# A change to a kernel

A Trainium2 kernel in Tile for eight cores. Each change is traced through the code before it is run; then its result is given, and at the end why.

## The inputs

From the reference program:

~~~python
D_MODEL = 1024
BATCH = 1
SEQ = 512
DEPTH = 1
HG_WIDTH = D_MODEL // 2
HG_HEAD_DIM = 128
HG_HEADS = HG_WIDTH // HG_HEAD_DIM
ML_WIDTH = D_MODEL - HG_WIDTH
ML_V_DIM = 128
ML_HEADS = ML_WIDTH // ML_V_DIM
ML_QK_DIM = ML_V_DIM // 2
D_MIX = HG_WIDTH + ML_WIDTH
CONV_WIDTH = 4
D_FF = 2816
CHUNK = 64
EPS = 1e-6
SPLIT_SIZES = (HG_WIDTH, HG_WIDTH, HG_WIDTH, HG_WIDTH,
               ML_HEADS * ML_QK_DIM, ML_HEADS * ML_QK_DIM,
               ML_WIDTH, ML_WIDTH,
               ML_HEADS, ML_HEADS)
D_IN = 4 * HG_WIDTH + 2 * ML_HEADS * ML_QK_DIM + 2 * ML_WIDTH + 2 * ML_HEADS
kernel_name = "hymba_hgrn2_mlstm_macaron_sandwich"
_drawn_inputs = setup_float32
def setup_float32(seed: int = 0) -> dict:
    key = jax.random.key(0)
    ks = jax.random.split(key, 16)
    nrm = jax.random.normal
    gate_bias = jnp.concatenate([
        0.1 * nrm(ks[8], (DEPTH, ML_HEADS)),
        jnp.linspace(3.0, 6.0, ML_HEADS)[None, :] + 0.1 * nrm(ks[9], (DEPTH, ML_HEADS))], axis=-1)
    return {
        "x": nrm(ks[0], (BATCH, SEQ, D_MODEL), jnp.float32),
        "norm_pre": 1.0 + 0.05 * nrm(ks[1], (DEPTH, 3, D_MODEL)),
        "norm_post": 1.0 + 0.05 * nrm(ks[2], (DEPTH, 3, D_MODEL)),
        "ffn1_w_in": nrm(ks[3], (DEPTH, D_MODEL, 2 * D_FF)) * D_MODEL ** -0.5,
        "ffn1_w_out": nrm(ks[4], (DEPTH, D_FF, D_MODEL)) * D_FF ** -0.5,
        "w_mix_in": nrm(ks[5], (DEPTH, D_MODEL, D_IN)) * D_MODEL ** -0.5,
        "conv_w": nrm(ks[6], (DEPTH, CONV_WIDTH, 2 * ML_HEADS * ML_QK_DIM)) * CONV_WIDTH ** -0.5,
        "conv_b": 0.02 * nrm(ks[7], (DEPTH, 2 * ML_HEADS * ML_QK_DIM)),
        "mlstm_gate_bias": gate_bias,
        "hgrn_lb_logits": 0.5 * nrm(ks[10], (DEPTH + 1, HG_WIDTH)),
        "hgrn_norm": 1.0 + 0.05 * nrm(ks[11], (DEPTH, HG_WIDTH)),
        "mlstm_norm": 1.0 + 0.05 * nrm(ks[12], (DEPTH, ML_WIDTH)),
        "w_mix_out": nrm(ks[13], (DEPTH, D_MIX, D_MODEL)) * D_MIX ** -0.5,
        "ffn2_w_in": nrm(ks[14], (DEPTH, D_MODEL, 2 * D_FF)) * D_MODEL ** -0.5,
        "ffn2_w_out": nrm(ks[15], (DEPTH, D_FF, D_MODEL)) * D_FF ** -0.5,
    }
def setup_float32(seed=0):
    import zlib
    import numpy as np
    out = dict(_drawn_inputs(seed))
    spreads = {}
    factors = {'conv_b': 4.876}
    for name, (base, spread) in spreads.items():
        noise = np.random.default_rng([zlib.crc32(name.encode()), seed]).standard_normal(out[name].shape)
        drawn = base * np.exp(spread * noise) if base else spread * noise
        out[name] = __import__('jax').numpy.asarray(drawn.astype(out[name].dtype))
    for name, factor in factors.items():
        out[name] = (out[name] * factor).astype(out[name].dtype)
    return out
def setup_inputs():
    return {k: jnp.asarray(v).astype(jnp.bfloat16) for k, v in setup_float32(0).items()}
~~~

## The kernel

This version passes the check below. Parts that the changes do not touch are left out, as marked.

~~~python
import numpy as np
import ml_dtypes
from concourse import mybir
import concourse.bass as bass
BF = mybir.dt.bfloat16
F32 = mybir.dt.float32
AF = mybir.ActivationFunctionType
OP = mybir.AluOpType
GROUPS = [list(range(8))]
EPS = 1e-6
LB_FLOOR = float(np.exp(-10.0))
def input_shard_spec():
    allax = ("core_a", "core_b", "hbm")
    return {
        "ffn1_w_out": (None, allax, None),
        "ffn2_w_out": (None, allax, None),
    }
def const_table():
    p = np.arange(128)
    ident = np.eye(128)
    ones = np.ones((128, 128))
    bd64 = (p[:, None] // 64 == p[None, :] // 64)
    m16 = (p[:, None] // 16 == p[None, :] // 16) & (p[:, None] <= p[None, :])
    mc = p[:, None] <= p[None, :]
    vm = p[:, None] // 16 == np.arange(8)[None, :]
    t = np.concatenate([ident, ones, bd64, m16, mc, vm], axis=1)
    return t.astype(ml_dtypes.bfloat16)
ACT_SET = {AF.Silu: "S", AF.Tanh: "S", AF.Ln: "N", AF.Exp: "N"}
SET_NAME = {"S": "silu_and_others", "N": "natural_log_exp_and_others"}
BANKS = 7
SWITCH = 1283.0
SW_WAIT, SW_COST, HALF_BIAS = 1500.0, 6000.0, 5000.0
BIAS = {}
FILL = 0.7
class Bank:
    def __init__(self, shape, dt):
        self.shape, self.dt, self.real, self.ops, self.slot, self.left = shape, dt, None, [], None, 0
    def __getitem__(self, key):
        return Lazy(self, (("__getitem__", (key,), {}),))
class Lazy:
    def __init__(self, root, chain):
        self.root, self.chain = root, chain
    def _more(self, name, a, k):
        return Lazy(self.root, self.chain + ((name, a, k),))
    def __getitem__(self, key):
        return self._more("__getitem__", (key,), {})
    def rearrange(self, *a, **k):
        return self._more("rearrange", a, k)
    def unsqueeze(self, *a):
        return self._more("unsqueeze", a, {})
    def resolve(self):
        v = self.root.real
        for name, a, k in self.chain:
            v = getattr(v, name)(*a, **k)
        return v
def real(v):
    return v.resolve() if isinstance(v, Lazy) else v
def is_ap(v):
    return isinstance(v, (bass.AP, Lazy))
def width(v):
    n = 1
    for _, c in list(v.ap)[1:]:
        n *= c
    return n
def nbytes(dt):
    return 2 if dt == BF else 4
class Op:
    pass
class Recorder:
    def __init__(self):
        self.ops, self.acc, self.tag = [], {}, ("", 0)
    def add(self, eng, emit, outs, ins_, cost, kind="c", aset=None, disjoint=False, lat=0.0, name="", hold=None):
        o = Op()
        o.i, o.eng, o.emit, o.cost, o.kind, o.set, o.lat, o.name = len(self.ops), eng, emit, cost, kind, aset, lat, name
        o.pred, o.succ, o.banks, o.earliest, o.tag, o.alt = {}, [], [], 0.0, self.tag, None
        acc = []
        for v, w in [(x, False) for x in ins_] + [(x, True) for x in outs]:
# ... lines 78 to 87 left out
            for (q, qw, qr, qd) in self.acc.get(key, ()):
                if q is o or not (w or qw) or (disjoint and w and qw and qd):
                    continue
                if qr[0] < r[1] and r[0] < qr[1] and qr[2] < r[3] and r[2] < qr[3]:
                    o.pred[q] = True
            acc.append((key, (o, w, r, disjoint)))
        for key, a in acc:
# ... lines 95 to 99 left out
class Eng:
    def __init__(self, rec, eng, target):
        self.rec, self.eng, self.target = rec, eng, target
    def __getattr__(self, meth):
        def call(*a, disjoint=False, **k):
            outs = [k["out"]] if "out" in k else [a[0]]
            outs += [k["accum_out"]] if "accum_out" in k else []
            ins_ = [v for v in (a if "out" in k else a[1:]) if is_ap(v)]
            ins_ += [v for n, v in k.items() if n not in ("out", "accum_out") and is_ap(v)]
            ps = any(isinstance(v, Lazy) for v in ins_)
            aset = None
            if self.eng == "PE":
                src = k["rhs"] if meth == "matmul" else a[1]
                n = width(src) if not isinstance(src, Lazy) else 128
                if meth == "matmul" and nbytes(src.dtype) == 4:
                    n *= 4
                cost = max(26.0, 0.512 * n)
            else:
                n = width(outs[0])
                if self.eng == "ACT":
                    cost = (50.0 if ps else 92.0) + 0.84 * n
                    cost += 190.0 if "accum_out" in k else 0.0
                    for v in a:
                        aset = ACT_SET.get(v, aset) if isinstance(v, AF) else aset
                else:
                    f32 = ps or any(nbytes(v.dtype) == 4 for v in ins_ + outs if not isinstance(v, Lazy) and width(v) > 4)
                    if "scan" in meth:
                        cost = 60 + 2.1 * n
                    elif f32:
                        cost = 65 + 1.05 * n
                    elif meth in ("tensor_copy", "memset", "tensor_scalar", "tensor_scalar_mul"):
                        cost = 65 + 0.27 * n
                    else:
                        cost = 65 + (0.53 if meth != "scalar_tensor_tensor" else 1.05) * n
            fn = getattr(self.target, meth)
            def emit():
                return fn(*[real(v) for v in a], **{n_: real(v) for n_, v in k.items()})
            return self.rec.add(self.eng, emit, outs, ins_, cost, aset=aset, disjoint=disjoint, name=meth)
        return call
class Either:
    def __init__(self, rec, dve, act):
        self.rec, self.dve, self.act = rec, dve, act
    def copy(self, out, in_, **k):
        return self.both(lambda e: e.copy(out, in_, **k), lambda e: e.tensor_copy(out, in_, **k))
    def scale(self, out, in_, col):
        return self.both(lambda e: e.activation(out, in_, AF.Copy, scale=col), lambda e: e.tensor_scalar_mul(out, in_, col))
    def affine(self, out, in_, mul, add):
        return self.both(lambda e: e.activation(out, in_, AF.Identity, scale=mul, bias=add),
                         lambda e: e.tensor_scalar(out, in_, mul, add, op0=OP.mult, op1=OP.add))
    def both(self, on_act, on_dve):
        o = on_dve(self.dve)
        scratch = Recorder()
        self.act.rec = scratch
        a = on_act(self.act)
        self.act.rec = self.rec
        for b in a.banks:
            b.ops.remove(a)
        o.alt = {"DVE": (o.cost, o.emit), "ACT": (a.cost, a.emit)}
        return o
LAT = {("PE", "PE"): 0.0, ("ACT", "ACT"): 190.0, ("DVE", "DVE"): 125.0}
def latency(a, b):
    if a.eng == b.eng and a.kind == "c":
        return LAT.get((a.eng, b.eng), 0.0)
    if a.eng == "PE":
        return 200.0
    if a.kind == "c":
        return 700.0 if b.kind == "x" else 230.0
    return a.lat
def list_schedule(ops, bias):
    for o in reversed(ops):
        o.path = o.cost + max([latency(o, q) + q.path for q in o.succ], default=0.0)
    for o in ops:
        o.prio = 1e6 - o.i if o.kind == "l" else 1e7 + o.path if o.kind == "x" else o.path + bias.get(o.tag, HALF_BIAS * (1 - o.tag[1]))
    free = {"PE": 0.0, "ACT": SWITCH, "DVE": 0.0, "DMA": 0.0}
    aset = "N"
    banks, holder = [0.0] * BANKS, [None] * BANKS
    waits = {}
    for o in ops:
        o.np, o.ready, o.switch = len(o.pred), o.earliest, None
        for b in o.banks:
            if b.ops[0] is o:
                b.slot, b.left = None, len(b.ops)
                b.out = {q for m in b.ops if m.eng == "PE" for q in m.pred if b not in q.banks}
                b.out -= {q for q in b.out if any(m in q.pred for m in b.ops)}
                for q in b.out:
                    waits.setdefault(q, []).append(b)
                b.wait = len(b.out)
    avail = {e: [] for e in free}
    def enter(o):
        for e in o.alt or (o.eng,):
            avail[e].append(o)
    for o in ops:
        if o.np == 0:
            enter(o)
    for _ in range(len(ops)):
        best = None
        bank = min((banks[j] for j in range(BANKS) if holder[j] is None), default=None)
        for e, lst in avail.items():
            f = free[e]
            cands, s0 = [], None
            for o in lst:
                r = o.ready if o.ready > f else f
                if e == "PE":
                    for b in o.banks:
                        if b.slot is None:
                            if bank is None or b.wait:
                                r = None
                            elif bank > r:
                                r = bank
                            break
                    if r is None:
                        continue
                if s0 is None or r < s0:
                    s0 = r
                cands.append((r, o))
# ... lines 215 to 227 left out
            else:
                o = max((c[1] for c in cands if c[0] <= s0 + 1), key=lambda q: q.prio)
            best = (s0, e, o)
        assert best is not None, "no bank free"
        s, e, o = best
        for k in o.alt or (o.eng,):
            avail[k].remove(o)
        o.eng = e
        if o.alt:
            o.cost, o.emit = o.alt[e]
        if e == "ACT" and o.set is not None and o.set != aset:
            aset = o.switch = o.set
            s += SWITCH
        o.start, o.fin = s, s + o.cost
        free[e] = o.fin
        for b in o.banks:
            if b.slot is None:
                j = min((j for j in range(BANKS) if holder[j] is None), key=lambda j: banks[j])
                b.slot, holder[j] = j, b
            b.left -= 1
            if b.left == 0:
                holder[b.slot], banks[b.slot] = None, max(q.fin for q in b.ops) + 250
        for b in waits.get(o, ()):
            b.wait -= 1
        for q in o.succ:
            q.np -= 1
            q.ready = max(q.ready, o.fin + latency(o, q))
            if q.np == 0:
                enter(q)
    return max(o.fin for o in ops)
def bc(ap, shape):
    return ap.to_broadcast(shape)
def kernel(tc, ins, outs):
    nc = tc.nc
    out = outs[0]
    H2 = (0, 1)
    rec = Recorder()
    nv, na, nt = Eng(rec, "DVE", nc.vector), Eng(rec, "ACT", nc.scalar), Eng(rec, "PE", nc.tensor)
    ne = Either(rec, nv, na)
    with tc.sbuf_pool(name="sb", bufs=1) as sb, tc.psum_pool(name="ps", bufs=1) as psp:
        pool = {}
        def T(shape, dt, name, share=None):
            if share is None:
                return sb.tile(shape, dt, name=name)
            if share not in pool:
                pool[share] = sb.tile(shape, dt, name=share)
            return pool[share]
        def PS(shape=(128, 256), dt=F32):
            return Bank(shape, dt)
        def load(dst, src, run=512, q=None):
            size = width(dst) * dst.ap[0][1] * 2
            rate = 334.0 if run >= 512 else 175.0
            o = rec.add("DMA", lambda: (q or nc.sync).dma_start(out=dst, in_=src), [dst], [], max(380.0, size / rate), kind="l", lat=900.0)
            o.earliest = 5000.0
            return o
        def after(dma, inst):
            tc.add_manual_dep(dma.ins, inst.ins.name, mybir.DependencyInfo(mybir.DependencyClass.Sync, mybir.DependencyReason.DATA), reason="load order")
        def exchange(dst, src, cost, **pat):
            (kind, p), = pat.items()
            def emit(cc):
                inc = cc.remote_dma_broadcast_einops(dst[1], src, remote_sem=cc.sems[0], **pat)
                cc.wait_inc(cc.sems[0], inc or 16, acquire=[dst[0]])
            o = rec.add("DMA", emit, [dst[0]], [src], cost, kind="x", lat=1000.0)
            o.shared = dst[0]
            return o
        def first(q, dst, src, t):
            q.dma_start(out=dst, in_=src)
            rec.add("DMA", lambda: None, [dst], [], 10.0, kind="l", lat=900.0).earliest = t
        cst = T([128, 648], BF, "cst")
        tab = nc.inline_tensor(const_table(), name="ctab")
# ... lines 298 to 313 left out
        vm = cst[:, 640:648]
# ... lines 315 to 342 left out
        def load_cols(name, parts):
            n = sum(c for _, c in parts)
            t = T([128, 8, n], BF, name)
            o = 0
            for off, c in parts:
                load(t[:, :, o:o + c], wm[:, :, bass.ds(off, c)], run=max(2 * c, 64))
                o += c
            return t
# ... lines 351 to 353 left out
        w_qk = load_cols("w_qk", [(head * 64 + 2048, 64), (head * 64 + 2304, 64)])
        w_v = load_cols("w_v", [(pid * 64 + 1024, 64), (pid * 64 + 2560, 64)])
        w_go = load_cols("w_go", [(pid * 64 + 1536, 64), (pid * 64 + 3072, 64)])
        wmo = T([128, 8, 1024], BF, "wmo")
        wmod = ins["w_mix_out"][0]
        for r in range(0, 8, 2):
            for b in range(2):
                load(wmo[64 * b:64 * b + 64, r:r + 2, :], wmod[512 * b + 64 * r:512 * b + 64 * r + 128, :].rearrange("(r p) c -> p r c", p=64))
        rmask = T([128, 16, 16], F32, "rmask")
        nv.memset(rmask[:], 1.0)
        nv.memset(rmask[:, :, 0:1], 0.0)
        onesf = T([128, 1], F32, "onesf")
        nv.memset(onesf[:], 1.0)
        eps = T([128, 1], F32, "eps")
        nv.memset(eps[:], EPS)
        half = T([128, 1], F32, "half")
        nv.memset(half[:], 0.5)
        qkp = [T([128, 259], BF, f"qkp{h}") for h in H2]
        nv.memset(qkp[0][:, 0:3], 0.0)
        x0s = []
        pxs = []
        for h in H2:
            x0 = T([128, 8, 32], BF, f"x0_{h}")
            px = PS((128, 8, 64), BF)
            pxs.append((x0, px))
        px = pxs[0][1]
        for k in range(8):
            nt.transpose(px[:, k, :], xin[:, 128 * k:128 * k + 128], ident[0:64, 0:64])
        for h in H2:
            nv.tensor_copy(pxs[h][0][:], px[:, :, 32 * h:32 * h + 32])
            x0s.append(pxs[h][0])
        pr = PS((128, 48), BF)
        nt.transpose(pr[:], rows[:], ident[0:48, 0:48])
        cols = T([128, 48], F32, "cols")
        nv.tensor_copy(cols[:], pr[:])
# ... lines 389 to 394 left out
        def rstd(ss, shape, n, nm):
            v = T(shape, F32, nm + "v")
            na.activation(v[:], ss, AF.Ln, scale=1.0 / n, bias=eps[:])
            o = T(shape, BF, nm + "o")
            na.activation(o[:], v[:], AF.Exp, scale=-0.5)
            return o[:]
        def step(f):
            def run(h, *a):
                was, rec.tag = rec.tag, (f.__name__, h)
                r = f(h, *a)
                rec.tag = was
                return r
            return run
        def newton(ss, shape, n, nm):
            V = nv
# ... lines 410 to 421 left out
            return yf
        def colsum(sq, n_k):
            p = PS((128, 32))
            for k in range(n_k):
                nt.matmul(p[:], lhsT=ones, rhs=sq[:, k, :], start=(k == 0), stop=(k == n_k - 1))
            return p
# ... lines 428 to 458 left out
        def pre_a(h, a, x):
            nm = f"pre{a}{h}"
            sq = T([128, 8, 32], BF, nm + "sq")
            na.activation(sq[:], x[:], AF.Square)
            xg = T([128, 8, 32], BF, nm + "xg")
            nv.tensor_tensor(xg[:], x[:], bc(gpre[a].unsqueeze(2), [128, 8, 32]), op=OP.mult)
            st[h]["sq"], st[h]["xg"] = sq, xg
        @step
        def pre_b(h, a):
            nm = f"pre{a}{h}"
            p = colsum(st[h]["sq"], 8)
            r = (newton if nm[:-1] in ("post0", "pre1") else rstd)(p[:], [128, 32], 1024, nm)
            y = T([128, 8, 32], BF, nm + "y")
            st[h]["ytrig"] = nv.tensor_mul(y[:], st[h]["xg"][:], bc(r.unsqueeze(1), [128, 8, 32]))
            ag = T([128, 8, 256], BF, nm + "ag", share=f"ag{h}{a % 2}")
            exchange((ag[:], ag[:]), y[:].rearrange("p k t -> p (k t)"), 1500.0, repeat="R p f -> S p R f")
            st[h]["xn"] = ag[:].rearrange("p r (k t) -> p r k t", k=8)
        @step
        def post_a(h, a, p):
            nm = f"post{a}{h}"
            sq = T([128, 8, 32], BF, nm + "sq")
            na.activation(sq[:], p, AF.Square)
            fg = T([128, 8, 32], BF, nm + "fg")
            nv.tensor_mul(fg[:], p, bc(gpost[a].unsqueeze(2), [128, 8, 32]))
            st[h]["osq"], st[h]["ofg"] = sq, fg
# ... lines 484 to 520 left out
        def fout(h, n, lo, hi):
# ... lines 522 to 525 left out
            for oc in range(lo, hi):
                p = PS()
                for m in range(3):
                    mm = 128 if m < 2 else 96
                    nt.matmul(p[:], lhsT=wo[0:mm, m, 128 * oc:128 * oc + 128], rhs=hh[0:mm, m, :],
                                     start=(m == 0), stop=(m == 2))
                src = p[:].rearrange("p (r t) -> p r t", r=8)
                ne.copy(part[:, :, oc, :], src, disjoint=True)
        @step
        def rs(h, n):
            part = st[h]["part"]
            rv = T([128, 8, 8, 32], BF, f"f{n}{h}rv", share=f"rv{h}")
            exchange((rv[:], rv[:].rearrange("p r k t -> p r (k t)")), part[:].rearrange("p r k t -> p r (k t)"), 1500.0, rearrange="R p S f -> S p R f")
            st[h]["rv"] = rv
        @step
        def rsum(h):
            p = PS((128, 8, 32))
            for s in range(8):
                nt.matmul(p[:], lhsT=ident, rhs=st[h]["rv"][:, s, :, :], start=(s == 0), stop=(s == 7))
            return p[:]
        start(0)
# ... lines 547 to 550 left out
        pr2 = PS((128, 8), BF)
        nt.transpose(pr2[:], rows2[:], ident[0:8, 0:8])
        mcol = T([128, 8], F32, "mcol")
        nv.tensor_copy(mcol[:], pr2[:])
        convw, convb, mixg = mcol[:, 2:6], mcol[:, 6:7], mcol[:, 7:8]
        lbt = T([128, 4], F32, "lbt")
        nv.tensor_sub(lbt[:, 0:1], mcol[:, 0:1], mcol[:, 1:2])
        na.activation(lbt[:, 0:1], lbt[:, 0:1], AF.Tanh, scale=0.5)
        nv.tensor_scalar(lbt[:, 1:2], lbt[:, 0:1], 0.5, 0.5, op0=OP.mult, op1=OP.add)
        nv.tensor_scalar_max(lbt[:, 1:2], lbt[:, 1:2], LB_FLOOR)
        nv.tensor_scalar(lbt[:, 2:3], lbt[:, 1:2], -0.5, 0.5, op0=OP.mult, op1=OP.add)
        nv.tensor_add(lbt[:, 3:4], lbt[:, 1:2], lbt[:, 2:3])
        nc2 = T([128, 1], F32, "nc2")
        nv.tensor_scalar_mul(nc2[:], lbt[:, 2:3], -1.0)
        c2, c1 = lbt[:, 2:3], lbt[:, 3:4]
        gbp = PS((128, 2))
        nt.matmul(gbp[:], lhsT=ones[0:1, :], rhs=gbr[:], start=True, stop=True)
        gb = T([128, 2], F32, "gb")
        nv.tensor_copy(gb[:], gbp[:])
        dg = T([128, 4, 128], BF, "dg")
        for j in range(4):
            ne.scale(dg[:, j, :], ident, convw[:, j:j + 1])
        wgr = T([128, 8, 2, 128], BF, "wgr")
        nv.tensor_copy(wgr[:], bc(w_gt[:].unsqueeze(3), [128, 8, 2, 128]))
        fout(0, 1, 0, 8)
        rs(0, 1)
        fin(1, 1, 0)
        fin(1, 1, 1)
        post_a(0, 0, rsum(0))
        fin(1, 1, 2, 0)
        x1a = post_b(0, 0, x0s[0])
        pre_a(0, 1, x1a)
# ... lines 583 to 588 left out
        def proj(h, w, lo=0, hi=128):
            p = PS()
            xn = st[h]["xn"]
            for k in range(8):
                nt.matmul(p[:], lhsT=w[:, k, lo:hi], rhs=xn[:, :, k, :], start=(k == 0), stop=(k == 7))
            return p
        mx = [dict(), dict()]
        @step
        def p_hf(h):
            d = mx[h]
            p = proj(h, w_hf)
            th = d["th"] = T([128, 256], F32, f"th{h}")
            na.activation(th[:], p[:], AF.Tanh, scale=0.5)
            kk = d["kk"] = T([128, 256], BF, f"kk{h}")
            ne.affine(kk[:], th[:], nc2[:], c2)
        @step
        def p_gf(h):
            d = mx[h]
            p = proj(h, wgr[:, :, 1, :])
            ab = d["ab"] = T([128, 256], F32, f"ab{h}")
            na.activation(ab[:], p[:], AF.Abs, bias=gb[:, 1:2])
            na.activation(ab[:], ab[:], AF.Tanh, scale=0.5)
            mn = d["mn"] = T([128, 256], F32, f"mn{h}")
            nv.tensor_scalar(mn[:], p[:], gb[:, 1:2], 0.0, op0=OP.add, op1=OP.min)
        @step
        def p_hq(h):
            d = mx[h]
            p = proj(h, w_hq)
            qs = d["qs"] = T([128, 256], BF, f"qs{h}")
            na.activation(qs[:], p[:], AF.Silu)
        @step
        def p_qk(h):
            p = proj(h, w_qk)
            ne.copy(qkp[h][:, 3:259], p[:])
            if h == 0:
                nv.tensor_copy(qkp[1][:, 0:3], qkp[0][:, 256:259])
        @step
        def p_gi(h):
            d = mx[h]
            p = proj(h, wgr[:, :, 0, :])
            gi = d["gi"] = T([128, 256], F32, f"gi{h}")
            na.activation(gi[:], p[:], AF.Identity, bias=gb[:, 0:1])
        @step
        def p_v(h):
            d = mx[h]
            p = proj(h, w_v)
            vT = d["vT"] = T([128, 256], BF, f"vT{h}")
            ne.copy(vT[:], p[:])
        @step
        def conv(h):
            d = mx[h]
            pc = PS()
            for j in range(4):
                nt.matmul(pc[:], lhsT=dg[:, j, :], rhs=qkp[h][:, j:j + 256], start=(j == 0), stop=(j == 3))
            mq = d["mq"] = T([64, 256], BF, f"mq{h}")
            mk = d["mk"] = T([64, 256], BF, f"mk{h}")
            na.activation(mq[:], pc[0:64, :], AF.Silu, bias=convb[0:64])
            na.activation(mk[:], pc[64:128, :], AF.Silu, bias=convb[64:128])
        @step
        def vtr(h):
            d = mx[h]
            pv = PS((128, 2, 128), BF)
            for j in H2:
                nt.transpose(pv[:, j, :], d["vT"][:, 128 * j:128 * j + 128], ident)
            vv = d["vv"] = T([128, 2, 128], BF, f"vv{h}")
            ne.copy(vv[:], pv[:])
            vbd = d["vbd"] = T([128, 2, 64, 8], BF, f"vbd{h}")
            for j in H2:
                nv.tensor_tensor(vbd[:, j], bc(vv[:, j, 0:64].unsqueeze(2), [128, 64, 8]),
                                        bc(vm.unsqueeze(1), [128, 64, 8]), op=OP.mult)
        @step
        def p_go(h):
            d = mx[h]
            p = proj(h, w_go)
            gs = d["gs"] = T([128, 256], BF, f"gs{h}")
            na.activation(gs[:], p[:], AF.Tanh, scale=0.5)
            ne.affine(gs[:], gs[:], 0.5, half[:])
            nv.tensor_mul(gs[0:64], gs[0:64], p[0:64, :])
        @step
        def logs(h):
            d = mx[h]
            lf = T([128, 256], F32, f"lf{h}", share=f"lf{h}")
            na.activation(lf[:], d["th"][:], AF.Ln, scale=c2, bias=c1)
            ls = T([128, 256], F32, f"ls{h}", share=f"ls{h}")
            na.activation(ls[:], d["ab"][:], AF.Ln, scale=0.5, bias=half[:])
            P = d["P"] = T([128, 16, 16], F32, f"P{h}")
            nv.tensor_tensor_scan(P[:].rearrange("p a b -> p (a b)"), rmask[:].rearrange("p a b -> p (a b)"), lf[:],
                                         0.0, op0=OP.mult, op1=OP.add)
            D = d["D"] = T([128, 16, 16], F32, f"D{h}")
            nv.tensor_sub(D[:], P[:], bc(P[:, :, 7:8], [128, 16, 16]))
            A = d["A"] = T([128, 17], F32, f"A{h}")
            nv.tensor_add(A[:, 0:15], D[:, 0:15, 15], P[:, 1:16, 7])
            nv.tensor_copy(A[:, 15:16], D[:, 15, 15:16])
            nv.tensor_copy(A[:, 16:17], P[:, 0, 7:8])
            Az0 = d["Az0"] = T([128, 16], F32, f"Az0{h}")
            nv.memset(Az0[:, 0:1], -1.0e4)
            nv.tensor_copy(Az0[:, 1:16], A[:, 1:16])
            Bc = d["B"] = T([128, 256], F32, f"B{h}")
            nv.tensor_tensor_scan(Bc[:], d["mn"][:], ls[:], 0.0 if h == 0 else mx[0]["B"][:, 255:256], op0=OP.add, op1=OP.add)
            u = d["u"] = T([128, 256], F32, f"u{h}")
            nv.tensor_sub(u[:], d["gi"][:], Bc[:])
            M = d["M"] = T([128, 256], F32, f"M{h}")
            nv.tensor_tensor_scan(M[:], u[:], u[:], 0.0 if h == 0 else mx[0]["M"][:, 255:256], op0=OP.max, op1=OP.max)
        @step
        def hexp(h):
            d = mx[h]
            Df = d["D"][:].rearrange("p a b -> p (a b)")
            ek = T([128, 256], BF, f"ek{h}")
            eq = T([128, 256], BF, f"eq{h}")
            Ae = d["Ae"] = T([128, 17], F32, f"Ae{h}")
            na.activation(ek[:], Df, AF.Exp, scale=-1.0)
            na.activation(eq[:], Df, AF.Exp)
            na.activation(Ae[:], d["A"][:], AF.Exp)
# ... lines 702 to 705 left out
            ka = d["ka"] = T([128, 16, 16], BF, f"ka{h}")
            nv.tensor_mul(ka[:], kd[:].rearrange("p (a b) -> p a b", b=16), bc(Ae[:, 0:16].unsqueeze(2), [128, 16, 16]))
            Az = d["Az"] = T([128, 32, 16], F32, f"Az{h}")
            na.activation(Az[:], bc(d["Az0"][:].unsqueeze(1), [128, 32, 16]), AF.Exp)
            if h == 1:
                d0 = d["d0"] = T([128, 128], BF, "d0")
                ne.scale(d0[:], ident, Ae[:, 0:1])
                T16 = d["T16"] = T([128, 64], BF, "T16")
                ne.scale(T16[:], mx[0]["S"][:, 15, :], Ae[:, 16:17])
        @step
        def hmm1(h):
            d = mx[h]
            psc = PS((128, 2, 128))
            for j in H2:
                nt.matmul(psc[:, j, :], lhsT=d["kd"][:, 128 * j:128 * j + 128], rhs=d["qd"][:, 128 * j:128 * j + 128],
                                 start=True, stop=True)
            PT = d["PT"] = T([128, 2, 128], BF, f"PT{h}")
            nv.tensor_mul(PT[:], psc[:], bc(m16.unsqueeze(1), [128, 2, 128]))
            pkt = PS((128, 2, 128), BF)
            for j in H2:
                nt.transpose(pkt[:, j, :], d["ka"][:, 8 * j:8 * j + 8, :].rearrange("p a b -> p (a b)"), ident)
            kt = d["kt"] = T([128, 2, 128], BF, f"kt{h}")
            ne.copy(kt[:], pkt[:])
        @step
        def hmm2(h):
            d = mx[h]
            S = d["S"] = T([128, 16, 64], BF, f"S{h}")
            Sv = T([128, 1024], BF, f"Sv{h}", share=f"junk{h}")[:].rearrange("p (v i) -> p v i", i=16)
            for q in H2:
                pu = PS((128, 32, 16))
                for j in H2:
                    nt.matmul(pu[:, :, 8 * j:8 * j + 8], lhsT=d["kt"][:, j, :], rhs=d["vbd"][:, j, 32 * q:32 * q + 32, :],
                                     start=True, stop=(h == 0 or j == 1), skip_group_check=True)
                    if h == 1 and j == 0:
                        nt.matmul(pu[:, :, 0], lhsT=d["d0"][:], rhs=d["T16"][:, 32 * q:32 * q + 32],
                                         start=False, stop=True, skip_group_check=True)
                nv.tensor_tensor_scan(Sv[:, 32 * q:32 * q + 32, :].rearrange("p v i -> p (v i)"),
                                             d["Az"][:].rearrange("p v i -> p (v i)"), pu[:].rearrange("p v i -> p (v i)"),
                                             0.0, op0=OP.mult, op1=OP.add)
                ne.copy(S[:, :, 32 * q:32 * q + 32].rearrange("p i v -> p v i"), Sv[:, 32 * q:32 * q + 32, :], disjoint=True)
        @step
        def mE(h):
            d = mx[h]
            M, u = d["M"], d["u"]
            puc = PS((128, 2))
            for j in H2:
                nt.matmul(puc[:, j:j + 1], lhsT=u[0:1, 128 * j:128 * j + 128], rhs=onesf[0:1, 0:1], start=True, stop=True)
            uc = T([128, 2], F32, f"uc{h}")
            ne.copy(uc[:], puc[:])
            E = T([128, 2, 128], F32, f"E{h}")
            for j in H2:
                nv.tensor_scalar(E[:, j, :], M[:, 128 * j:128 * j + 128], uc[:, j:j + 1], 0.0, op0=OP.subtract, op1=OP.max)
            Eb = T([128, 2, 128], BF, f"Eb{h}")
            na.activation(Eb[:], E[:], AF.Exp, scale=-1.0)
            Em = d["Em"] = T([128, 2, 128], BF, f"Em{h}")
            nv.tensor_tensor(Em[:], Eb[:], bc(mc.unsqueeze(1), [128, 2, 128]), op=OP.mult)
            Mend = M[:].rearrange("p (j t) -> p j t", t=128)[:, :, 127]
            prev = [None if h == 0 else mx[0]["M"][:, 255:256], M[:, 127:128]]
            wsd = T([128, 4], F32, f"wsd{h}")
            nv.tensor_sub(wsd[:, 0:2], uc[:], Mend)
            nv.memset(wsd[:, 2:3], 0.0)
            for j in H2:
                if prev[j] is not None:
                    nv.tensor_sub(wsd[:, 2 + j:3 + j], prev[j], Mend[:, j:j + 1])
            wse = d["wse"] = T([128, 4], F32, f"wse{h}")
            na.activation(wse[:], wsd[:], AF.Exp)
            qi = d["qi"] = T([64, 2, 128], BF, f"qi{h}")
            xe = T([64, 2, 128], BF, f"xe{h}")
            for j in H2:
                if prev[j] is not None:
                    na.activation(xe[:, j, :], M[0:64, 128 * j:128 * j + 128], AF.Exp, scale=-1.0, bias=prev[j][0:64])
                    nv.scalar_tensor_tensor(qi[:, j, :], d["mq"][:, 128 * j:128 * j + 128], 0.125, xe[:, j, :],
                                                   op0=OP.mult, op1=OP.mult)
            mm_ = T([128, 256], F32, f"mm{h}", share=f"ls{h}")
            nv.tensor_tensor(mm_[64:128], M[64:128], d["B"][64:128], op=OP.add)
            em = d["em"] = T([128, 256], F32, f"em{h}")
            na.activation(em[64:128], mm_[64:128], AF.Exp, scale=-1.0)
            wv = d["wv"] = T([128, 2, 128], BF, f"wv{h}")
            for j in H2:
                if 2 * h + j < 3:
                    ne.scale(wv[:, j, 0:64], d["vv"][:, j, 64:128], wse[:, j:j + 1])
                    ne.scale(wv[:, j, 64:128], ones[:, 0:64], wse[:, j:j + 1])
        @step
        def msc(h):
            d = mx[h]
            mk, mq = d["mk"], d["mq"]
            pmt = PS((128, 2, 64), BF)
            for j in H2:
                nt.transpose(pmt[:, j, :], mk[:, 128 * j:128 * j + 128], ident[0:64, 0:64])
            mkt = d["mkt"] = T([128, 2, 64], BF, f"mkt{h}")
            ne.copy(mkt[:], pmt[:])
            psm = PS((128, 2, 128))
            for j in H2:
                nt.matmul(psm[:, j, :], lhsT=mk[:, 128 * j:128 * j + 128], rhs=mq[:, 128 * j:128 * j + 128],
                                 start=True, stop=True)
            PM = d["PM"] = T([128, 2, 128], BF, f"PM{h}")
            nv.scalar_tensor_tensor(PM[:].rearrange("p a b -> p (a b)"), psm[:].rearrange("p a b -> p (a b)"), 0.125,
                                           d["Em"][:].rearrange("p a b -> p (a b)"), op0=OP.mult, op1=OP.mult)
        Cs = [None] * 4
        Cb = [None] * 4
        @step
        def mstate(h):
            d = mx[h]
            for j in H2:
                g = 2 * h + j
                if g == 3:
                    continue
                pU = PS((64, 128))
                nt.matmul(pU[:], lhsT=d["mkt"][:, j, :], rhs=d["wv"][:, j, :], start=True, stop=True)
                Cs[g] = T([64, 128], F32, f"Cs{g}")
                if g == 0:
                    ne.copy(Cs[g][:], pU[:])
                else:
                    nv.scalar_tensor_tensor(Cs[g][:], Cs[g - 1][:], d["wse"][0:64, 2 + j:3 + j], pU[:],
                                                   op0=OP.mult, op1=OP.add)
                Cb[g] = T([64, 128], BF, f"Cb{g}")
                nv.tensor_copy(Cb[g][:], Cs[g][:])
        @step
        def mout(h):
            d = mx[h]
            pn, pd = PS(), PS()
            for (p, num) in ((pd, False), (pn, True)):
                for j in H2:
                    g = 2 * h + j
                    lhs = d["vv"][:, j, 64:128] if num else ones[:, 0:64]
                    o = p[64:128, 128 * j:128 * j + 128]
                    nt.matmul(o, lhsT=lhs, rhs=d["PM"][:, j, :], start=True, stop=(g == 0))
                    if g:
                        cl = Cb[g - 1][:, 0:64] if num else Cb[g - 1][:, 64:128]
                        nt.matmul(o, lhsT=cl, rhs=d["qi"][:, j, :], start=False, stop=True)
            d["pn"], d["pd"] = pn, pd
        @step
        def mfin(h):
            d = mx[h]
            O = d["O"]
            dd = T([128, 256], F32, f"dd{h}", share=f"lf{h}")
            na.activation(dd[64:128], d["pd"][64:128, :], AF.Abs)
            nv.tensor_max(dd[64:128], dd[64:128], d["em"][64:128])
            na.activation(dd[64:128], dd[64:128], AF.Ln)
            na.activation(dd[64:128], dd[64:128], AF.Exp, scale=-1.0)
            nv.tensor_mul(O[64:128, :], d["pn"][64:128, :], dd[64:128])
        @step
        def hout(h):
            d = mx[h]
            O = d["O"] = T([128, 256], BF, f"O{h}")
            po = PS()
            for j in H2:
                nt.matmul(po[0:64, 128 * j:128 * j + 128], lhsT=d["vv"][:, j, 0:64], rhs=d["PT"][:, j, :],
                                 start=True, stop=False, skip_group_check=True)
                for i in range(8 * j, 8 * j + 8):
                    if i:
                        l = d["S"][:, i - 1, :]
                    elif h:
                        l = d["T16"][:]
                    else:
                        continue
                    nt.matmul(po[0:64, 16 * i:16 * i + 16], lhsT=l, rhs=d["qd"][:, 16 * i:16 * i + 16],
                                     start=False, stop=(i % 8 == 7), skip_group_check=True)
            ne.copy(O[0:64, :], po[0:64, :])
        @step
        def mixsend(h):
            d = mx[h]
            O = d["O"]
            sq = T([128, 256], BF, f"mixsq{h}")
            nv.tensor_mul(sq[:], O[:], O[:])
            pss = PS()
            nt.matmul(pss[:], lhsT=bd64, rhs=sq[:], start=True, stop=True)
            snd = T([128, 8, 2, 32], BF, f"snd{h}")
            nv.scalar_tensor_tensor(snd[:, :, 0, :], O[:].rearrange("p (r t) -> p r t", r=8), mixg,
                                           d["gs"][:].rearrange("p (r t) -> p r t", r=8), op0=OP.mult, op1=OP.mult)
            ne.copy(snd[:, :, 1, :], pss[:].rearrange("p (r t) -> p r t", r=8))
            rv = d["rv"] = T([128, 8, 2, 32], BF, f"mrv{h}")
            exchange((rv[:], rv[:].rearrange("p r a t -> p r (a t)")), snd[:].rearrange("p r a t -> p r (a t)"), 400.0, rearrange="R p S f -> S p R f")
        @step
        def mixnorm(h):
            d = mx[h]
            rv2 = d["rv"][:].rearrange("p (h a) c t -> p h a c t", a=2)
            ssm = T([128, 4, 32], F32, f"ssm{h}")
            nv.tensor_add(ssm[:], rv2[:, :, 0, 1, :], rv2[:, :, 1, 1, :])
            r = rstd(ssm[:].rearrange("p a b -> p (a b)"), [128, 128], 128, f"mix{h}")
            r = r.rearrange("p (a b) -> p a b", a=4)
            mixT = d["mixT"] = T([128, 4, 2, 32], BF, f"mixT{h}")
            for a in range(2):
                nv.tensor_mul(mixT[:, :, a, :], rv2[:, :, a, 0, :], r)
        @step
        def outproj(h):
            d = mx[h]
            pm = PS((128, 8, 32))
            for oc in range(8):
                for r in range(8):
                    nt.matmul(pm[:, oc, :], lhsT=wmo[:, r, 128 * oc:128 * oc + 128], rhs=d["mixT"][:, r // 2, r % 2, :],
                                     start=(r == 0), stop=(r == 7))
            return pm[:]
        @step
        def finish(h, x3):
            pt = PS((128, 2, 128), BF)
            for j in H2:
                nt.transpose(pt[:, j, :], x3[:, j].rearrange("p a t -> p (a t)"), ident)
            yo = T([128, 256], BF, f"yo{h}")
            ne.copy(yo[:], pt[:].rearrange("p a b -> p (a b)"))
            ally = T([128, 8, 256], BF, f"ally{h}", share=f"ag{h}1")
            exchange((ally[:], ally[:]), yo[:], 1500.0, repeat="R p f -> S p R f")
            o = out[0].rearrange("(hh r t) (kk c) -> hh kk t r c", hh=2, t=32, kk=4)[h]
            for kk in range(4):
                eng = nc.sync if kk % 2 == 0 else nc.scalar
                rec.add("DMA", lambda eng=eng, kk=kk: eng.dma_start(out=o[kk], in_=ally[32 * kk:32 * kk + 32]), [], [ally[32 * kk:32 * kk + 32]],
                        400.0, kind="o", lat=2000.0)
# ... lines 913 to 992 left out
        def open_next():
            if exch:
                o = exch.pop(0)
                m = tc.collective(replica_groups=GROUPS, shared_outs=[o.shared], sems=1, stream=f"s{len(exch) % 4}")
                opened.append((m, m.__enter__()))
        with tc.manual_schedule(engines={mybir.EngineType.PE, mybir.EngineType.Activation, mybir.EngineType.Pool,
# ... lines 999 to 1002 left out
            warm = psp.tile([128, 512], F32, name="warm", tag="warm")
            pe_end = 6500.0
            for key, _, o in events:
                for b in o.banks:
                    if b.real is None:
                        t = psp.tile([128, 512], F32, name=f"bank{b.slot}", tag=f"bank{b.slot}")
# ... lines 1009 to 1033 left out
~~~

## The check

Each version is built for the chip and then run in the instruction-level simulator with its race detector on. The run must end, and the outputs must be finite and agree with the reference within bounds. A version can fail by a data race, a semaphore race, a deadlock, NaN or inf, wrong values, a read of memory that it has not written, or a refusal by the build. The simulator fills memory that was never written with NaN and refuses most reads of bytes that still belong to an earlier tile. Tile gives a tile its slot at its first write; tiles of one tag take their slots in the order in which the code first writes them, while other ready work may be reordered; a deadlock over slots is found when the kernel is built.

## Change 1, to the kernel above

~~~diff
--- before.py
+++ after.py
@@ -22,7 +22,7 @@
     bd64 = (p[:, None] // 64 == p[None, :] // 64)
     m16 = (p[:, None] // 16 == p[None, :] // 16) & (p[:, None] <= p[None, :])
     mc = p[:, None] <= p[None, :]
-    vm = p[:, None] // 16 == np.arange(8)[None, :]
+    vm = p[:, None] // 16 % 2 == np.arange(8)[None, :]
     t = np.concatenate([ident, ones, bd64, m16, mc, vm], axis=1)
     return t.astype(ml_dtypes.bfloat16)
 ACT_SET = {AF.Silu: "S", AF.Tanh: "S", AF.Ln: "N", AF.Exp: "N"}
@@ -143,6 +143,11 @@
         return self.both(lambda e: e.copy(out, in_, **k), lambda e: e.tensor_copy(out, in_, **k))
     def scale(self, out, in_, col):
         return self.both(lambda e: e.activation(out, in_, AF.Copy, scale=col), lambda e: e.tensor_scalar_mul(out, in_, col))
+    def relu_add(self, out, in_, col):
+        return self.both(lambda e: e.activation(out, in_, AF.Relu, bias=col),
+                         lambda e: e.tensor_scalar(out, in_, col, 0.0, op0=OP.add, op1=OP.max))
+    def square(self, out, in_):
+        return self.both(lambda e: e.activation(out, in_, AF.Square), lambda e: e.tensor_mul(out, in_, in_))
     def affine(self, out, in_, mul, add):
         return self.both(lambda e: e.activation(out, in_, AF.Identity, scale=mul, bias=add),
                          lambda e: e.tensor_scalar(out, in_, mul, add, op0=OP.mult, op1=OP.add))
@@ -363,7 +368,7 @@
         nv.memset(rmask[:], 1.0)
         nv.memset(rmask[:, :, 0:1], 0.0)
         onesf = T([128, 1], F32, "onesf")
-        nv.memset(onesf[:], 1.0)
+        nv.memset(onesf[:], -1.0)
         eps = T([128, 1], F32, "eps")
         nv.memset(eps[:], EPS)
         half = T([128, 1], F32, "half")
@@ -567,6 +572,8 @@
         nt.matmul(gbp[:], lhsT=ones[0:1, :], rhs=gbr[:], start=True, stop=True)
         gb = T([128, 2], F32, "gb")
         nv.tensor_copy(gb[:], gbp[:])
+        ngb = T([128, 1], F32, "ngb")
+        nv.tensor_scalar_mul(ngb[:], gbp[:, 1:2], -1.0)
         dg = T([128, 4, 128], BF, "dg")
         for j in range(4):
             ne.scale(dg[:, j, :], ident, convw[:, j:j + 1])
@@ -609,7 +616,7 @@
             na.activation(ab[:], p[:], AF.Abs, bias=gb[:, 1:2])
             na.activation(ab[:], ab[:], AF.Tanh, scale=0.5)
             mn = d["mn"] = T([128, 256], F32, f"mn{h}")
-            nv.tensor_scalar(mn[:], p[:], gb[:, 1:2], 0.0, op0=OP.add, op1=OP.min)
+            na.activation(mn[:], p[:], AF.Relu, scale=-1.0, bias=ngb[:])
         @step
         def p_hq(h):
             d = mx[h]
@@ -652,10 +659,10 @@
                 nt.transpose(pv[:, j, :], d["vT"][:, 128 * j:128 * j + 128], ident)
             vv = d["vv"] = T([128, 2, 128], BF, f"vv{h}")
             ne.copy(vv[:], pv[:])
-            vbd = d["vbd"] = T([128, 2, 64, 8], BF, f"vbd{h}")
-            for j in H2:
-                nv.tensor_tensor(vbd[:, j], bc(vv[:, j, 0:64].unsqueeze(2), [128, 64, 8]),
-                                        bc(vm.unsqueeze(1), [128, 64, 8]), op=OP.mult)
+            vbd = d["vbd"] = T([128, 2, 64, 2], BF, f"vbd{h}")
+            for j in H2:
+                nv.tensor_tensor(vbd[:, j], bc(vv[:, j, 0:64].unsqueeze(2), [128, 64, 2]),
+                                 bc(vm[:, 0:2].unsqueeze(1), [128, 64, 2]), op=OP.mult)
         @step
         def p_go(h):
             d = mx[h]
@@ -684,7 +691,7 @@
             nv.memset(Az0[:, 0:1], -1.0e4)
             nv.tensor_copy(Az0[:, 1:16], A[:, 1:16])
             Bc = d["B"] = T([128, 256], F32, f"B{h}")
-            nv.tensor_tensor_scan(Bc[:], d["mn"][:], ls[:], 0.0 if h == 0 else mx[0]["B"][:, 255:256], op0=OP.add, op1=OP.add)
+            nv.tensor_tensor_scan(Bc[:], d["mn"][:], ls[:], 0.0 if h == 0 else mx[0]["B"][:, 255:256], op0=OP.subtract, op1=OP.add)
             u = d["u"] = T([128, 256], F32, f"u{h}")
             nv.tensor_sub(u[:], d["gi"][:], Bc[:])
             M = d["M"] = T([128, 256], F32, f"M{h}")
@@ -734,8 +741,10 @@
             for q in H2:
                 pu = PS((128, 32, 16))
                 for j in H2:
-                    nt.matmul(pu[:, :, 8 * j:8 * j + 8], lhsT=d["kt"][:, j, :], rhs=d["vbd"][:, j, 32 * q:32 * q + 32, :],
-                                     start=True, stop=(h == 0 or j == 1), skip_group_check=True)
+                    for g in range(4):
+                        nt.matmul(pu[:, :, 8 * j + 2 * g:8 * j + 2 * g + 2], lhsT=d["kt"][32 * g:32 * g + 32, j, :],
+                                  rhs=d["vbd"][32 * g:32 * g + 32, j, 32 * q:32 * q + 32, :], start=True,
+                                  stop=(h == 0 or j == 1 or g > 0), skip_group_check=True, tile_position=(32 * g, 0))
                     if h == 1 and j == 0:
                         nt.matmul(pu[:, :, 0], lhsT=d["d0"][:], rhs=d["T16"][:, 32 * q:32 * q + 32],
                                          start=False, stop=True, skip_group_check=True)
@@ -754,7 +763,7 @@
             ne.copy(uc[:], puc[:])
             E = T([128, 2, 128], F32, f"E{h}")
             for j in H2:
-                nv.tensor_scalar(E[:, j, :], M[:, 128 * j:128 * j + 128], uc[:, j:j + 1], 0.0, op0=OP.subtract, op1=OP.max)
+                ne.relu_add(E[:, j, :], M[:, 128 * j:128 * j + 128], uc[:, j:j + 1])
             Eb = T([128, 2, 128], BF, f"Eb{h}")
             na.activation(Eb[:], E[:], AF.Exp, scale=-1.0)
             Em = d["Em"] = T([128, 2, 128], BF, f"Em{h}")
@@ -762,7 +771,7 @@
             Mend = M[:].rearrange("p (j t) -> p j t", t=128)[:, :, 127]
             prev = [None if h == 0 else mx[0]["M"][:, 255:256], M[:, 127:128]]
             wsd = T([128, 4], F32, f"wsd{h}")
-            nv.tensor_sub(wsd[:, 0:2], uc[:], Mend)
+            nv.scalar_tensor_tensor(wsd[:, 0:2], uc[:], -1.0, Mend, op0=OP.mult, op1=OP.subtract)
             nv.memset(wsd[:, 2:3], 0.0)
             for j in H2:
                 if prev[j] is not None:
@@ -867,7 +876,7 @@
             d = mx[h]
             O = d["O"]
             sq = T([128, 256], BF, f"mixsq{h}")
-            nv.tensor_mul(sq[:], O[:], O[:])
+            ne.square(sq[:], O[:])
             pss = PS()
             nt.matmul(pss[:], lhsT=bd64, rhs=sq[:], start=True, stop=True)
             snd = T([128, 8, 2, 32], BF, f"snd{h}")
~~~

### Trace

1. Hunks in order.
 - `vm` becomes `p // 16 % 2 == column`: the const table keeps 8 columns, of which only 0 and 1 can be nonzero.
 - `Either` gains `relu_add` and `square`.
 - `onesf` is filled with -1.0.
 - New tile `ngb` [128,1], F32, from `gbp[:, 1:2]`.
 - `mn` is now a ScalarE Relu with `scale=-1.0, bias=ngb[:]`.
 - `vbd` shrinks to [128, 2, 64, 2] and uses `vm[:, 0:2]`.
 - The `Bc` scan takes `op0=OP.subtract`.
 - `hmm2` replaces each K=128 `kt`/`vbd` matmul by four K=32 matmuls with `tile_position=(32 * g, 0)`, into the same bank `pu`.
 - `E` uses `relu_add`; `wsd[:, 0:2]` uses `scalar_tensor_tensor` with -1.0.
 - `mixsend` squares on either engine.

2. Do the mask and `vbd` still select the right tokens? Partition 0..15 gives column 0, 16..31 column 1, 32..47 column 0, and 112..127 column 1. With g=0, partitions 0..31 feed columns 8j+0 and 8j+1. With g=1, partitions 32..63 feed 8j+2 and 8j+3. With g=3, partitions 96..127 feed 8j+6 and 8j+7. The old mask sent `p // 16` to the same column. Both broadcasts have shape [128, 64, 2], and `nv.tensor_tensor(vbd[:, j], ...)` writes all of `vbd` for j=0 and 1. The selection is equivalent.

3. Does the sign of `onesf` reach all its readers? Among the printed lines only `rhs=onesf[0:1, 0:1]` in `mE` reads it, so `uc` = -u. Then `relu_add` gives max(M + uc, 0) = max(M - u, 0), as before, with either form. `scalar_tensor_tensor(wsd[:, 0:2], uc[:], -1.0, Mend, ...)` gives u - Mend, as before. `uc` is [128,2] F32 in SBUF, legal as a bias or a pointer scalar. Readers in the omitted lines cannot be checked.

4. Is `ngb` written before it is read? `nv.tensor_scalar_mul(ngb[:], gbp[:, 1:2], -1.0)` follows the matmul into `gbp`, beside the existing copy, with one PSUM input on VectorE. The recorder lists `gbp` as input and `ngb` as output, and the Relu's `bias=ngb[:]` is a keyword access pattern, so it counts as an input. The result is max(-p - b, 0) = -min(p + b, 0). The negation is right.

5. Does the scan with subtract compensate? The call passes `d["mn"]` as first data and `ls` as second. With state on the left of the subtraction, B = B_prev - mn + ls, which equals the old recurrence. With data on the left, it would be mn - B_prev + ls, with the carry alternating in sign. Earlier uses had commutative op0 (mult, add, max), so they do not decide the order. The Trainium skill does not say which operand comes first. This stays an open risk of wrong values.

6. `square` on `O` in `mixsend`: the ACT form reads SBUF bf16 and writes `sq`, and the DVE form is the old line. `both` drops the scratch operation's bank entries, and `O` has no bank. Relu and Square carry no entry in `ACT_SET`, as the existing Square and Abs do. The Trainium skill's ScalarE page says cheap functions such as relu appear in every set as filler, which covers Relu.

7. Now `hmm2`, h=0, q=0, j=0. `pu = PS((128, 32, 16))` holds 512 fp32 values per partition, 2048 bytes: exactly one bank. The g=0 matmul reads `kt[0:32, 0, :]`, writing 128 output partitions at columns 0 and 1 of each of 32 v groups. g=1 reads partitions 32..63 and writes columns 2 and 3; g=2 writes 4 and 5; g=3 writes 6 and 7. j=1 does the same for columns 8..15. Operands start at 0, 32, 64 and 96, matching `tile_position`; 128 output columns from position 0 fit. The operands look legal.

8. What orders these four writes? All are on PE and differ only by row tile: (0,0), (32,0), (64,0), (96,0). Each output covers all four quadrants of the one bank. The Trainium skill's PSUM page says different row tiles may not access one PSUM bank at the same time, and that two such writes into one bank × quadrant raise the collision, with wrong sums for small writes. The TensorE tiling section says matmuls on different row groups run concurrently, starting about 4 ns apart. Disjoint columns do not help, since the conflict is by bank and quadrant.

9. Could a wait separate them? The recorder can add `o.pred` edges, but for PE to PE `LAT` is 0.0 and the edge yields only issue order on one queue. The dependency tracker likewise gives two TensorE instructions queue order only, which is enough except across row tiles. Nothing printed places a semaphore wait between g=0 and g=1, and each `pu` tile is shared by all four. So h=0, q=0 already has an unordered pair, and the same recurs for j=1, q=1 and h=1. That is a PSUM bank conflict.

10. Was such a pair in the code before? `mout` uses K=128 then K=64, and `msc` K=64, all starting at partition 0; `mE` uses K=1 at partition 0; `fout` uses 96 or 128 rows from 0. None places two matmuls on distinct row positions of one mode in one bank. The pattern is new here.

11. The written bits are a second question, for h=1, j=0. g=0 has `start=True` and sets bits on columns 0 and 1. g=1, g=2 and g=3 each have `start=True`, and each clears the bits of the whole 2 KiB bank over the quadrants written. After g=3 only columns 6 and 7 have bits set. Then `nt.matmul(pu[:, :, 0], lhsT=d["d0"][:], ..., start=False, ...)` meets clear bits and overwrites column 0 instead of adding. The first 16-token update of the second half is lost if the recorded order holds. Before, one start covered columns 0..7 and the d0 matmul followed at once, so it added. `skip_group_check=True` hides this from the group check. The full region logic in `add` and the schedule are partly left out, so a different placement of g=1..3 is not excluded.

12. Ranking. The row-tile conflict of steps 8 and 9 occurs first, in half 0, on any issue order that keeps these matmuls close together, and the race detector runs during simulation. The lost accumulation of step 11 is finite and would show only at the final comparison, as would the scan order of step 5. Space shrinks through `vbd` and grows by one [128,1] tile. The forecast is that the detector reports the unordered writes of different row tiles into one `pu` bank; the main alternative is wrong values from the cleared bits.

Verdict before the run: it fails with a data race (chance of passing: 6 in 100).

### Result

The version failed with a data race.

~~~text
concourse.bass_interp.WorkerRaceCondition: Worker process crashed during simulation: 1 (exit code 1), 2 (exit code 1), 3 (exit code 1), 4 (exit code 1), 5 (exit code 1), 6 (exit code 1), 7 (exit code 1), 8 (exit code 1)
Worker 1 raised bass_rust.PsumBankConflict: PSUM bank conflict (core 0): PE WRITE(bank3_1001) and the earlier PE WRITE(bank3_1001) both use PSUM bank 4, partitions 0-31, and nothing orders them: the earlier instruction is PE instruction #668 and engine PE is only synchronized with PE instructions through #652. PSUM collision: two Tensor Engine matmuls from different row tiles (stationary operands at SBUF partitions 0 and 32, tiling mode 32x128) write the same PSUM bank quadrant (partitions 0-127 and 0-127) without ordering. The PE array runs different row tiles of one tiling mode concurrently; [cut]
Prior Instruction I-1002 :  PE Matmult wait:S[DVE_88]>=105 out=[dt.float32@bank3_1001_set:[[512, 128], [16, 32], [1, 2]]] in=[dt.bfloat16@vbd0_231_set:[[256, 32], [1, 64]], dt.bfloat16@kt0_240_set:[[256, 32], [1, 128]]] start_tensor_calc=True stop_tensor_calc=True tile_size=(32, 128) tile_position=(0, 0) ldweights=False  layer=timed_kernel
Current Instruction I-1006 :  PE Matmult out=[dt.float32@bank3_1001_set+2:[[512, 128], [16, 32], [1, 2]]] in=[dt.bfloat16@vbd0_231_set+8192:[[256, 32], [1, 64]], dt.bfloat16@kt0_240_set+8192:[[256, 32], [1, 128]]] start_tensor_calc=True stop_tensor_calc=True tile_size=(32, 128) tile_position=(32, 0) ldweights=False  layer=timed_kernel
Prior Instruction Traceback:
File "kernel.py", line 1036, in kernel
b = o.emit()
File "kernel.py", line 136, in emit
return fn(*[real(v) for v in a], **{n_: real(v) for n_, v in k.items()})
~~~

## Trying a fix

Steps 8 and 9 found this fault: PE I-1002 (`kt0`/`vbd0`, partition 0) and I-1006 (partition 32) both write `bank3_1001` unordered. A repair must give each row tile its own bank; that also mends the bits of step 11. Step 5's operand order is made harmless too.

~~~diff
--- before.py
+++ after.py
@@ -692,5 +692,5 @@
             nv.tensor_copy(Az0[:, 1:16], A[:, 1:16])
             Bc = d["B"] = T([128, 256], F32, f"B{h}")
-            nv.tensor_tensor_scan(Bc[:], d["mn"][:], ls[:], 0.0 if h == 0 else mx[0]["B"][:, 255:256], op0=OP.subtract, op1=OP.add)
+            nv.tensor_tensor_scan(Bc[:], ls[:], d["mn"][:], 0.0 if h == 0 else mx[0]["B"][:, 255:256], op0=OP.add, op1=OP.subtract)
             u = d["u"] = T([128, 256], F32, f"u{h}")
             nv.tensor_sub(u[:], d["gi"][:], Bc[:])
@@ -739,16 +739,19 @@
             S = d["S"] = T([128, 16, 64], BF, f"S{h}")
             Sv = T([128, 1024], BF, f"Sv{h}", share=f"junk{h}")[:].rearrange("p (v i) -> p v i", i=16)
+            U = T([128, 128, 8], F32, f"U{h}")
+            for g in range(4):
+                pu = PS((128, 128, 2))
+                pv = pu[:].rearrange("p (v j) c -> p v j c", j=2)
+                for j in H2:
+                    nt.matmul(pv[:, :, j, :], lhsT=d["kt"][32 * g:32 * g + 32, j, :],
+                              rhs=d["vbd"][32 * g:32 * g + 32, j, :, :], start=True,
+                              stop=(h == 0 or j == 1 or g > 0), skip_group_check=True, tile_position=(32 * g, 0))
+                    if h == 1 and j == 0 and g == 0:
+                        nt.matmul(pv[:, :, 0, 0], lhsT=d["d0"][:], rhs=d["T16"][:],
+                                         start=False, stop=True, skip_group_check=True)
+                ne.copy(U[:, :, 2 * g:2 * g + 2], pu[:], disjoint=True)
             for q in H2:
-                pu = PS((128, 32, 16))
-                for j in H2:
-                    for g in range(4):
-                        nt.matmul(pu[:, :, 8 * j + 2 * g:8 * j + 2 * g + 2], lhsT=d["kt"][32 * g:32 * g + 32, j, :],
-                                  rhs=d["vbd"][32 * g:32 * g + 32, j, 32 * q:32 * q + 32, :], start=True,
-                                  stop=(h == 0 or j == 1 or g > 0), skip_group_check=True, tile_position=(32 * g, 0))
-                    if h == 1 and j == 0:
-                        nt.matmul(pu[:, :, 0], lhsT=d["d0"][:], rhs=d["T16"][:, 32 * q:32 * q + 32],
-                                         start=False, stop=True, skip_group_check=True)
                 nv.tensor_tensor_scan(Sv[:, 32 * q:32 * q + 32, :].rearrange("p v i -> p (v i)"),
-                                             d["Az"][:].rearrange("p v i -> p (v i)"), pu[:].rearrange("p v i -> p (v i)"),
+                                             d["Az"][:].rearrange("p v i -> p (v i)"), U[:, 64 * q:64 * q + 64, :].rearrange("p w x -> p (w x)"),
                                              0.0, op0=OP.mult, op1=OP.add)
                 ne.copy(S[:, :, 32 * q:32 * q + 32].rearrange("p i v -> p v i"), Sv[:, 32 * q:32 * q + 32, :], disjoint=True)
~~~

Each `pu` now sees one row position, plus the K=128 `d0` matmul, which follows the g=0, j=0 start while its bits are set. `U` holds index 16v + 8j + 2g + c, the order the scans need, and its copies wait only for their own bank. New risks: `U` adds 4 KiB per partition and half, four short banks replace two, and the left-out schedule and bank-view lines must accept that. The swapped scan needs its second operator to subtract `mn`. Chance of passing: 72 in 100.

The patched version was refused by the build.

~~~text
ValueError: Not enough space for pool "sb" with 211.75 kb per partition, max_allocated=0 in MemoryType.SB. There was 207.8740234375 kb per partition left
Pool allocated at kernel.py:272
~~~

### A second try, on top of the first

The run does not test the cause of the first try; its patch fell short on space, and the build refused it before any instruction ran. The message gives 211.75 kb per partition for pool "sb" against 207.8740234375 left, 3.876 too many. The patch calls `T([128, 128, 8], F32, f"U{h}")` once per half, without `share`: 1024 values of 4 bytes are 4 KiB, so 8 KiB for both. Without `U` the pool needs 203.75, which leaves room for one such tile. A repair has to save at least 3.876 kb. One `U` for both halves saves 4 and leaves 207.75, while keeping the updates in F32. The second half's copies must then follow the first half's scans of `U`, an order that the recorder and Tile derive from the accesses. `share="U"` reuses the mechanism behind `lf{h}` and `ls{h}`.

~~~diff
--- before.py
+++ after.py
@@ -739,5 +739,5 @@
             S = d["S"] = T([128, 16, 64], BF, f"S{h}")
             Sv = T([128, 1024], BF, f"Sv{h}", share=f"junk{h}")[:].rearrange("p (v i) -> p v i", i=16)
-            U = T([128, 128, 8], F32, f"U{h}")
+            U = T([128, 128, 8], F32, f"U{h}", share="U")
             for g in range(4):
                 pu = PS((128, 128, 2))
~~~

The pool should need 207.75 kb against 207.874, so it fits by about 0.12. The second half's copies now wait for the first half's scans. At most its banks for g=1 to 3 can be held meanwhile, since g=0 waits for `T16`; four of seven stay free, so no circular wait is seen. Unverified remain the bank view for (128, 128, 2), the mix of K=32 and K=128 in the g=0 bank, and the scan's subtraction. Chance of passing: 73 in 100.

The patched version passed the check.

The pass confirms that one bank per row tile, copied into `U`, ends the bank conflict with right values, and that one shared `U` fits (not run on a chip). It cures the fault and keeps the row tiles and the narrow `vbd`. It gives up direct scans of PSUM, and overlap between the halves' use of `U`. The first try called a bank for each row tile a must, which is too strict: a semaphore wait between the writes of different row tiles, or the full-height matmuls of the old code, would also remove the conflict. The `Bc` swap was not tested alone. The count of held banks rests partly on left-out scheduler lines.

## Why change 1 failed

The deciding rule stands in the message and on the Trainium skill's PSUM page: different row tiles of one mode run concurrently and must not write the same bank quadrant unordered. Queue order does not suffice across them. Before the change each full-height matmul was the array's only row tile, so queue order was enough.

A chip is expected to show the fault too: the page measured error 1004 at four or more fp32 columns per matmul, and each of these writes 64 (not run on a chip here).

The trace in hindsight. Steps 7 to 9 decided it: four row positions, one 2048-byte bank, nothing but queue order. Their recounts hold.

Step 11's second fault, a later `start=True` clearing the bits before the `d0` matmul adds, follows from the PSUM page, but the failing run stopped in the first half. The patched version lacks it: in the g=0 bank `d0` is recorded between the starts of j=0 and j=1.

Step 5's operand order stays open. The patched version has `op0=OP.add` with `ls` first, which is right under either order, so its pass does not show what `op0=OP.subtract` would have given. Step 3 and step 11 conceded left-out lines.

To carry over. When matmuls use different row tiles of one tiling mode, for example after one matmul is split along its contraction rows, check whether their outputs share a PSUM bank and quadrant. If they do, disjoint columns and program order on the Tensor engine do not make that safe; separate banks or a real wait between the writes do.
